# A change to a kernel

A Trainium2 kernel in Tile. Each change is traced through the code before it is run; then its result is given, and at the end why.

## The inputs

From the reference program:

~~~python
D_MODEL = 1024
BATCH = 1
SEQ = 512
DEPTH = 2
DEC_BATCH = 8
DEC_SEQ = 4
PAST_LEN = 2048
PAGE_SIZE = 128
N_EVEN = (DEPTH + 1) // 2
N_ODD = DEPTH // 2
MIX_HALF = D_MODEL // 2
GLA_HEADS = 4
GLA_DV = MIX_HALF // GLA_HEADS
GLA_DK = GLA_DV // 2
GLA_RANK = 16
GLA_TAU = 16.0
GLA_CHUNK = 64
FOX_HEADS = 4
FOX_DH = MIX_HALF // FOX_HEADS
FOX_BLOCK = 128
FOX_BIAS_LO = 3.0
FOX_BIAS_HI = 9.0
POOL_WINDOWS = (2, 4, 8, 16)
POOL_GROUPS = 4
POOL_GC = D_MODEL // POOL_GROUPS
POOL_BUF = 15
D_FF = 4 * D_MODEL
EPS = 1e-6
IN_SIZES = (GLA_HEADS * GLA_DK, GLA_HEADS * GLA_DK, GLA_HEADS * GLA_DV, GLA_RANK, GLA_HEADS * GLA_DV,
            FOX_HEADS * FOX_DH, FOX_HEADS * FOX_DH, FOX_HEADS * FOX_DH, FOX_HEADS)
IN_COLS = sum(IN_SIZES)
kernel_name = "gla_fox_pool_hybrid_step"
_drawn_inputs = setup_inputs
def setup_inputs(seed: int = 0) -> dict:
    key = jax.random.key(seed)
    ks = jax.random.split(key, 24)
    n_pages = PAST_LEN // PAGE_SIZE
    n_pool = (DEC_BATCH * n_pages * 5) // 4
    nrm = lambda k, s: jax.random.normal(k, s, jnp.float32)
    page_table = jax.random.permutation(ks[0], n_pool)[:DEC_BATCH * n_pages].reshape(
        DEC_BATCH, n_pages).astype(jnp.int32)
    head_bias = jnp.linspace(FOX_BIAS_LO, FOX_BIAS_HI, FOX_HEADS).astype(jnp.float32)
    return {
        "x_prompt": nrm(ks[1], (BATCH, SEQ, D_MODEL)),
        "x_sample": nrm(ks[2], (DEC_BATCH, DEC_SEQ, D_MODEL)),
        "cache_fox_k": nrm(ks[3], (N_EVEN, n_pool, PAGE_SIZE, FOX_HEADS, FOX_DH)),
        "cache_fox_v": nrm(ks[4], (N_EVEN, n_pool, PAGE_SIZE, FOX_HEADS, FOX_DH)),
        "cache_fox_logf": jax.nn.log_sigmoid(
            head_bias + 0.5 * nrm(ks[5], (N_EVEN, n_pool, PAGE_SIZE, FOX_HEADS))),
        "state_gla": 0.5 * nrm(ks[6], (N_EVEN, DEC_BATCH, GLA_HEADS, GLA_DK, GLA_DV)),
        "state_pool": nrm(ks[7], (N_ODD, DEC_BATCH, POOL_BUF, D_MODEL)),
        "page_table": page_table,
        "norm_mix": 1.0 + 0.1 * nrm(ks[8], (DEPTH, D_MODEL)),
        "norm_mlp": 1.0 + 0.1 * nrm(ks[9], (DEPTH, D_MODEL)),
        "norm_final": 1.0 + 0.1 * nrm(ks[10], (D_MODEL,)),
        "w_in_even": nrm(ks[11], (N_EVEN, D_MODEL, IN_COLS)) * D_MODEL ** -0.5,
        "w_gate_up": nrm(ks[12], (N_EVEN, GLA_RANK, GLA_HEADS * GLA_DK)) * GLA_RANK ** -0.5,
        "b_gate": 0.1 * nrm(ks[13], (N_EVEN, GLA_HEADS * GLA_DK)),
        "gla_norm": 1.0 + 0.1 * nrm(ks[14], (N_EVEN, GLA_DV)),
        "b_forget": head_bias + 0.3 * nrm(ks[15], (N_EVEN, FOX_HEADS)),
        "w_out_even": nrm(ks[16], (N_EVEN, D_MODEL, D_MODEL)) * D_MODEL ** -0.5,
        "w_pool": nrm(ks[17], (N_ODD, POOL_GROUPS, POOL_GC, POOL_GC)) * POOL_GC ** -0.5,
        "pool_scale": 1.0 + 0.1 * nrm(ks[18], (N_ODD, D_MODEL)),
        "w_mlp_up": nrm(ks[19], (DEPTH, D_MODEL, D_FF)) * D_MODEL ** -0.5,
        "w_mlp_down": nrm(ks[20], (DEPTH, D_FF, D_MODEL)) * D_FF ** -0.5,
    }
def setup_inputs(seed=0):
    import zlib
    import numpy as np
    out = dict(_drawn_inputs(seed))
    spreads = {}
    factors = {}
    for name, (base, spread) in spreads.items():
        noise = np.random.default_rng([zlib.crc32(name.encode()), seed]).standard_normal(out[name].shape)
        drawn = base * np.exp(spread * noise) if base else spread * noise
        out[name] = __import__('jax').numpy.asarray(drawn.astype(out[name].dtype))
    for name, factor in factors.items():
        out[name] = (out[name] * factor).astype(out[name].dtype)
    return out
~~~

## The kernel

This version passes the check below. Parts that the changes do not touch are left out, as marked.

~~~python
import contextlib
import numpy as np
import concourse.bass as bass
import concourse.tile as tile
from concourse import mybir
F32 = mybir.dt.float32
F32R = mybir.dt.float32r
BF16 = mybir.dt.bfloat16
I32 = mybir.dt.int32
U32 = mybir.dt.uint32
AF = mybir.ActivationFunctionType
ALU = mybir.AluOpType
AX = mybir.AxisListType
P = 128
D = 1024
KT = D // P
NP_TOK = 512
NB = 8
NQ = 4
NS = NB * NQ
T = NP_TOK + NS
HT = T // 2
TW = T + NS
HW = TW // 2
PAGES = 16
# ... lines 26 to 34 left out
_C = {}
def _consts():
    parts = []
    at = 0
# ... lines 39 to 60 left out
    row = (i % 32)[:, None]
# ... lines 62 to 74 left out
class Builder:
# ... lines 76 to 78 left out
    def c(self, name, rows=P):
        at, n = _C[name]
        return self.cst[0:rows, at : at + n]
    def ld(self, out, in_):
        return self.nc.sync.dma_start(out, in_)
    def st(self, out, in_):
        return self.nc.gpsimd.dma_start(out, in_)
    def pages(self, dst, src, b, jg):
        for i in range(4):
            at = b * PAGES + jg * 4 + i
            eng = self.nc.gpsimd if i == 3 else self.nc.sync
            last = self.last_page.get(i == 3)
# ... lines 91 to 94 left out
    def tmp(self, shape, name, dt=F32):
        return self.ptmp.tile(shape, dt, name=name, tag="tmp")
    def hbuf(self, shape, name, dt=F32):
        return self.pbig.tile(shape, dt, name=name, tag="h")
    def bank(self, name, tag="s1"):
        if self.ps1 is None:
            return self.two(name)[:, 0, :]
        return self.ps1.tile([P, 512], F32, name=name, tag=tag, bufs={"s1": 3, "sc": 1}[tag])
    def two(self, name, pool=None):
        self.turn += 1
        pool = pool or (self.ps2 if self.ps1 is not None or self.turn % 2 else self.ps3)
        return pool.tile([P, 2, 512], F32, name=name, tag="mm")
# ... lines 107 to 113 left out
        for _ in range(3):
# ... lines 115 to 127 left out
    def norm_begin(self, ni, cut=False):
        self.xh, self.xl = self.split_tiles(f"x{ni}", cut)
        self.acc = self.tmp([P, T], f"acc{ni}")
    def norm_tile(self, ni, k, add=None):
# ... lines 132 to 144 left out
    def norm_pair(self, ni, i, half, add=None, split=True):
        nc = self.nc
        hs = slice(half * HT, half * HT + HT)
# ... lines 148 to 164 left out
    def norm_half(self, ni, half, pool):
        nc = self.nc
        ts = [(at, min(P, HT - at)) for at in range(0, HT, P)]
        nb = self.two(f"nb{ni}_{half}", pool)
        acc = self.accs.pop((ni, half))
        ms = self.psm.tile([P, 8], F32, name=f"ms{ni}_{half}", tag="ms")
        nc.vector.memset(ms, 1.0)
        for i, (at, n) in enumerate(ts):
            for j in range(2):
                nc.tensor.matmul(
                    nb[0:n, 1, i : i + 1], acc[:, j, at : at + n], self.c("ones")[:, 0:1], start=(j == 0), stop=(j == 1)
                )
        nc.vector.tensor_scalar(ms[:, 0:2], nb[:, 1, 0:2], 1.0 / D, EPS, op0=ALU.mult, op1=ALU.add)
        n = ts[2][1]
        nc.vector.tensor_scalar(ms[0:n, 2:3], nb[0:n, 1, 2:3], 1.0 / D, EPS, op0=ALU.mult, op1=ALU.add)
        r = self.rsqrt(ms[:, 0:3], 3, f"rs{ni}_{half}")
        self.spread(nb[:, 0, :], r, ts)
        return nb[:, 0, 0:HT]
    def inv_rms(self, ni, ts):
        nc = self.nc
        ps = self.bank(f"ssq{ni}_{ts[0]}")
        c = len(ts)
        ms = self.psm.tile([P, 8], F32, name=f"ms{ni}_{ts[0]}", tag="ms")
        if ts[-1][1] < P:
            nc.vector.memset(ms, 1.0)
        for i, (at, n) in enumerate(ts):
            nc.tensor.matmul(ps[0:n, i : i + 1], self.acc[:, at : at + n], self.c("ones")[:, 0:1], start=True, stop=True)
        full = sum(n == P for _, n in ts)
        nc.vector.tensor_scalar(ms[:, 0:full], ps[:, 0:full], 1.0 / D, EPS, op0=ALU.mult, op1=ALU.add)
        if full < c:
            n = ts[-1][1]
            nc.vector.tensor_scalar(ms[0:n, full:c], ps[0:n, full:c], 1.0 / D, EPS, op0=ALU.mult, op1=ALU.add)
        r = self.rsqrt(ms[:, 0:c], c, f"rs{ni}_{ts[0]}")
        return r
    def spread(self, out, r, ts, at0=0):
        for i, (at, n) in enumerate(ts):
            self.nc.tensor.matmul(
                out[:, at - at0 : at - at0 + n], r[0:n, i : i + 1].to_broadcast([n, P]), self.c("ident")[0:n, 0:n], start=True, stop=True
            )
    def norm_end(self, ni):
# ... lines 205 to 214 stand in the diff
        raw = self.pbig.tile([P, 1024], F32, name="w_" + name, tag="raw")
        self.ld(raw, src)
        hi, lo = out or (self.pbig.tile([P, 1024], F32R, name=f"w{j}_{name}", tag="w" + j) for j in "hl")
        nc.scalar.activation(hi, raw, AF.Copy)
        (sub or nc.vector).tensor_tensor(lo, raw, hi.bitcast(F32), op=ALU.subtract)
        return (hi.rearrange("p (k c) -> p k c", k=kt), lo.rearrange("p (k c) -> p k c", k=kt))
    def dense(self, ps, hi, lo, xh, xl, kts, cols, width=HT, m=P, halves=(0, 1), first=True, last=True):
        nc = self.nc
        n = len(kts)
        for i, (wk, xk) in enumerate(kts):
            for j, (w, x) in enumerate(((hi, xh), (hi, xl), (lo, xh))):
                for half in halves:
                    nc.tensor.matmul(
                        ps[0:m, half, 0:width],
                        w[:, wk, cols],
                        x[xk][:, half * width : (half + 1) * width],
                        start=(first and i == 0 and j == 0),
                        stop=(last and i == n - 1 and j == 2),
                    )
    def build(self):
        tc = self.tc
        with (
            tc.tile_pool(name="pc", bufs=1) as self.pc,
            tc.tile_pool(name="pA", bufs=1) as self.pA,
            tc.tile_pool(name="psm", bufs=2) as self.psm,
            tc.tile_pool(name="ptmp", bufs=6) as self.ptmp,
            tc.tile_pool(name="pbig", bufs=1) as pbig,
            tc.tile_pool(name="pd", bufs=1, space=bass.MemoryType.DRAM) as self.pd,
            tc.tile_pool(name="ps2", bufs=2, space=bass.MemoryType.PSUM) as self.ps2,
        ):
            bufs = {"raw": 3, "wh": 2, "wl": 2, "kv": 3, "h": 8}
            class Big:
                def tile(self, shape, dt, name, tag):
                    return pbig.tile(shape, dt, name=name, tag=tag, bufs=bufs[tag])
            self.pbig = Big()
            self.turn = 0
            self.accs = {}
            with (
                tc.tile_pool(name="pt", bufs=1) as self.patt,
                tc.tile_pool(name="ps1", bufs=4, space=bass.MemoryType.PSUM) as self.ps1,
# ... lines 255 to 257 left out
            self.ps1 = None
            with (
                tc.tile_pool(name="pw", bufs=1) as self.pw,
                tc.tile_pool(name="ps3", bufs=2, space=bass.MemoryType.PSUM) as self.ps3,
# ... lines 262 to 267 left out
    def start(self):
        nc, a = self.nc, self.a
        self.X = [self.hbuf([P, 4, T], f"xa{i}") for i in range(2)]
        self.cst = self.pc.tile([P, CONSTS.shape[1]], F32, name="cst")
        self.sml = self.pc.tile([P, 52], F32, name="sml")
        self.wg = self.patt.tile([16, 256], F32, name="wg")
        self.pt = self.pc.tile([1, P], I32, name="pt")
        self.idx = self.pc.tile([P, 1], I32, name="idx")
        wrf = self.tmp([P, KT, 36], "wrf")
# ... lines 277 to 282 stand in the diff
        self.gnorm = self.sml[:, 48:49]
        self.bgate = self.sml[:, 49:51]
        self.bforget = self.sml[:, 51:52]
        self.rfh = self.tmp([P, KT, 36], "rfh", F32R)
        self.rfl = self.tmp([P, KT, 36], "rfl", F32R)
# ... lines 288 to 295 stand in the diff
        allk = [(k, k) for k in range(KT)]
        full = slice(0, P)
        hp = self.tc.high_priority
        def piece(i):
            return self.weights(a["w_in"][i], f"in{i}")
        def proj(w, name):
            ps = self.two(name)
            self.dense(ps, w[0], w[1], self.xh, self.xl, allk, full)
            return ps
        def evac(dst, ps, scale=None):
            d2 = dst.rearrange("p (a n) -> p a n", a=2)
            if scale is None:
                nc.vector.tensor_tensor(d2, ps[:, :, 0:HT], self.rb2, op=ALU.mult)
            else:
                nc.vector.scalar_tensor_tensor(d2, ps[:, :, 0:HT], scale, self.rb2, op0=ALU.mult, op1=ALU.mult)
        la = self.patt.tile([P, 2, T], F32, name="la")
        F = self.patt.tile([36, T], F32, name="F")
        def gates(rf):
            z = self.hbuf([P, 3, T], "z")
            nc.gpsimd.memset(z[:, 2, :], 0.0)
            for p in range(2):
                pz = self.two(f"pz{p}")
                for half in range(2):
                    nc.tensor.matmul(
                        pz[:, half, 0:HT], self.wg[:, p * P : (p + 1) * P], rf[0:16, half * HT : (half + 1) * HT], start=True, stop=True
                    )
                nc.scalar.activation(
                    z[:, p, :].rearrange("p (a n) -> p a n", a=2), pz[:, :, 0:HT], AF.Identity, bias=self.bgate[:, p : p + 1]
                )
            nc.scalar.activation(z[32:36, 2, :], rf[32:36, :], AF.Identity, bias=self.bforget[32:36, :])
# ... lines 326 to 335 left out
            self.st(o["logfT"], z[32:36, 2, :])
# ... lines 337 to 344 left out
            nc.vector.tensor_tensor_scan(
                F[32:36, NP_TOK:T], self.c("maskG")[32:36, NP_TOK:T], z[32:36, 2, NP_TOK:T], 0.0, op0=ALU.mult, op1=ALU.add
            )
        def past_decay(S):
            lg = self.tmp([P, 512], "lg")
# ... lines 350 to 352 left out
            sc = self.tmp([P, 512], "sc")
            nc.vector.tensor_tensor_scan(sc, self.c("maskG")[:, 0:512], lg, 0.0, op0=ALU.mult, op1=ALU.add)
            tot = self.psm.tile([P, 4], F32, name="tot", tag="tot")
            nc.vector.tensor_copy(tot, sc.rearrange("p (h t) -> p h t", h=4)[:, :, P - 1])
            ps = self.bank("suf")
            nc.tensor.matmul(ps[:, 0:4], self.c("cross"), tot, start=True, stop=True)
            suf = self.psm.tile([P, 4], F32, name="suf", tag="suf")
            nc.vector.tensor_copy(suf, ps[:, 0:4])
            for h in range(4):
                sl = slice(h * P, (h + 1) * P)
                nc.vector.scalar_tensor_tensor(sc[:, sl], sc[:, sl], suf[:, h : h + 1], lg[:, sl], op0=ALU.add, op1=ALU.subtract)
            rd = self.pd.tile([4, P, P], F32, name="rd")
            self.st(rd.rearrange("h r t -> r h t"), sc.rearrange("r (h t) -> r h t", h=4))
            for h in range(4):
# ... lines 367 to 380 stand in the diff
                if b == 0:
                    st["ps"] = self.bank(f"sc{jg}", "sc")
                for h in range(4):
                    nc.tensor.matmul(
                        st["ps"][32 * h : 32 * h + 32, :],
                        QZ[:, h, b * 32 : b * 32 + 32],
                        kt[:, :, h * P : (h + 1) * P],
                        start=(b == 0),
                        stop=(b == NB - 1),
                    )
                if b == NB - 1:
                    sl = S[:, jg * 512 : (jg + 1) * 512]
                    nc.vector.tensor_tensor(sl, sl, st["ps"], op=ALU.add)
# ... lines 394 to 401 stand in the diff
                nc.tensor.transpose(ps[:, t * P : (t + 1) * P], vT[:, t * P : (t + 1) * P], self.c("ident"))
            nc.scalar.activation(v[:, :, h * P : (h + 1) * P], ps.rearrange("p (t n) -> p t n", t=4), AF.Copy)
            ps = self.bank(f"vts{name}{h}")
            nc.tensor.transpose(ps[0:NS, 0:P], vT[:, NP_TOK:T], self.c("ident"))
            nc.scalar.activation(vs[:, h * P : (h + 1) * P], ps[0:NS, 0:P], AF.Copy)
        def scores_new():
            ps = self.bank("snew")
            for h in range(4):
                nc.tensor.matmul(ps[32 * h : 32 * h + 32, 0:NS], qbT[:, h, NP_TOK:T], kbT[:, h, NP_TOK:T], start=True, stop=True)
            pf = self.bank("fnew")
            nc.tensor.matmul(pf[:, 0:NS], self.c("e4")[32:36, :], F[32:36, NP_TOK:T], start=True, stop=True)
            fnw = self.psm.tile([P, NS], F32, name="fnw", tag="fnw")
            nc.vector.tensor_copy(fnw, pf[:, 0:NS])
            nc.vector.tensor_tensor(fnw, ps[:, 0:NS], fnw, op=ALU.subtract)
            nc.gpsimd.memset(S[:, PAGES * P :], BIG)
            nc.vector.copy_predicated(S[:, PAGES * P :], self.c("fn").bitcast(U32), fnw)
        def fox_bias(h):
            pf = self.bank(f"fb{h}")
            nc.tensor.matmul(pf, self.c("ident")[32:36, 32 + h : 33 + h].to_broadcast([4, P]), F[32:36, 0:NP_TOK], start=True, stop=True)
            fb = self.tmp([P, NP_TOK], f"fb{h}")
            nc.scalar.activation(fb, pf, AF.Copy)
            return fb
        def fox_block(h, i, fb):
            n = (i + 1) * P
            dg = slice(i * P, n)
            ps = self.bank(f"fs{h}_{i}")
            nc.tensor.matmul(ps[:, 0:n], qbT[:, h, dg], kbT[:, h, 0:n], start=True, stop=False)
            nc.tensor.matmul(ps[:, dg], identb, latterb, start=False, stop=True)
            s = self.tmp([P, NP_TOK], f"s{h}_{i}")
            nc.vector.tensor_tensor(s[:, 0:n], ps[:, 0:n], fb[:, 0:n], op=ALU.subtract)
            st = self.psm.tile([P, 4], F32, name=f"st{h}_{i}", tag="st", bufs=4)
            nc.vector.tensor_reduce(st[:, 0:1], s[:, 0:n], op=ALU.max, axis=AX.X, negate=True)
            nc.scalar.activation(s[:, 0:n], s[:, 0:n], AF.Exp, bias=st[:, 0:1], accum_out=st[:, 1:2])
            nc.vector.reciprocal(st[:, 2:3], st[:, 1:2])
            nc.vector.tensor_scalar(s[:, 0:n], s[:, 0:n], st[:, 2:3], None, op0=ALU.mult)
            return s
# ... lines 438 to 448 left out
        def sample_softmax():
            sm = self.psm.tile([P, 12], F32, name="smx", tag="smx")
            cut = [slice(512 * i, 512 * i + 512 if i < 3 else PAGES * P + NS) for i in range(4)]
# ... lines 452 to 455 left out
            for i in range(4):
                nc.scalar.activation(S[:, cut[i]], S[:, cut[i]], AF.Exp, bias=sm[:, 1:2], accum_out=sm[:, 8 + i : 9 + i])
            nc.vector.tensor_reduce(sm[:, 2:3], sm[:, 8:12], op=ALU.add, axis=AX.X)
            nc.vector.reciprocal(sm[:, 3:4], sm[:, 2:3])
            for jg in range(4):
                nc.vector.tensor_scalar(S[:, cut[jg]], S[:, cut[jg]], sm[:, 3:4], None, op0=ALU.mult)
                ps = self.bank(f"pts{jg}")
                for i in range(4):
                    j = jg * 4 + i
                    nc.tensor.transpose(ps[:, i * P : (i + 1) * P], S[:, j * P : (j + 1) * P], self.c("ident"))
                nc.scalar.activation(S[:, jg * 512 : (jg + 1) * 512], ps, AF.Copy)
            ps = self.bank("ptn")
            nc.tensor.transpose(ps[0:NS, 0:P], S[:, PAGES * P :], self.c("ident"))
            PTn = self.psm.tile([NS, P], F32, name="PTn", tag="PTn", bufs=1)
            nc.scalar.activation(PTn, ps[0:NS, 0:P], AF.Copy)
            return PTn
        def pv(b, jg, st={}):
            bi = b % 4
            vt = kv.pop(("v", jg, b))
            with hp():
                if bi == 0 and jg == 0:
                    st["ps"] = self.bank(f"pv{b}", "sc")
                    nc.tensor.matmul(st["ps"], zb, self.cst.bitcast(BF16)[:, 0:512], start=True, stop=False)
                ps = st["ps"]
                for i in range(4):
                    for h in range(4):
                        nc.tensor.matmul(
                            ps[32 * h : 32 * h + NQ, bi * P : (bi + 1) * P],
                            S[:, (jg * 4 + i) * P + 32 * h + 4 * b : (jg * 4 + i) * P + 32 * h + 4 * b + 4],
                            vt[:, i, h * P : (h + 1) * P],
# ... lines 486 to 501 stand in the diff
                        for i in range(4):
                            nc.tensor.transpose(pt[:, i * P : (i + 1) * P], ob[:, i, :], self.c("ident"))
                        src = pt.rearrange("p (i h x) -> p h i x", i=4, h=4)[:, :, :, 0:NQ]
                        cs = slice(NP_TOK + 16 * (b // 4), NP_TOK + 16 * (b // 4) + 16)
                        hi = fh[:, :, cs].rearrange("p h (i q) -> p h i q", q=NQ)
                        lo = fl[:, :, cs].rearrange("p h (i q) -> p h i q", q=NQ)
                        nc.scalar.activation(hi, src, AF.Copy)
                        nc.vector.tensor_tensor(lo, src, hi.bitcast(F32), op=ALU.subtract)
        vq = [(b, jg) for b in range(NB) for jg in range(4)]
        def some_v(n):
            for _ in range(min(n, len(vq))):
                pv(*vq.pop(0))
                ahead()
        ssq = self.psm.tile([P, 17], F32, name="ssq", tag="ssq")
        dec = self.patt.tile([P, 2, 12], F32, name="dec")
        keep = {}
        def gla_prep(p):
            b = la[:, p, :]
            bp = b[:, 0:NP_TOK]
            q, k = qk[:, p, :], qk[:, 2 + p, :]
            nc.scalar.activation(dec[:, p, 0:4], bp.rearrange("p (t n) -> p t n", n=P)[:, :, P - 1], AF.Exp)
            nc.scalar.activation(dec[:, p, 4:12], b[:, NP_TOK:T].rearrange("p (t n) -> p t n", n=NQ)[:, :, NQ - 1], AF.Exp)
            G2 = self.hbuf([P, 4, T], f"G2_{p}")
            for lo_, hi_, B, mid, end in ((0, NP_TOK, 8, 3, 128), (NP_TOK, T, 4, 1, 4)):
                v = b[:, lo_:hi_].rearrange("p (t n) -> p t n", n=end)
                ref = v[:, :, end - 1 : end].to_broadcast([P, (hi_ - lo_) // end, end])
                g = G2[:, 3, lo_:hi_].rearrange("p (t n) -> p t n", n=end)
                nc.gpsimd.tensor_tensor(g, ref, v, op=ALU.subtract)
                v = b[:, lo_:hi_].rearrange("p (t n) -> p t n", n=B)
                ref = v[:, :, mid : mid + 1].to_broadcast([P, (hi_ - lo_) // B, B])
                g = G2[:, 1, lo_:hi_].rearrange("p (t n) -> p t n", n=B)
                nc.gpsimd.tensor_tensor(g, v, ref, op=ALU.subtract)
            nc.scalar.activation(G2[:, 0, :], G2[:, 1, :], AF.Exp, scale=-1.0)
            nc.scalar.activation(G2[:, 1, :], G2[:, 1, :], AF.Exp)
            nc.scalar.activation(G2[:, 2, :], b, AF.Exp)
# ... lines 537 to 539 left out
            QG = self.tmp([P, 2, 288], f"QG{p}")
            nc.gpsimd.memset(QG, 0.0)
            for h in range(2):
                rs = slice(64 * h, 64 * h + 64)
# ... lines 544 to 547 left out
            G1 = self.hbuf([P, 4, NP_TOK], f"G1_{p}")
# ... lines 549 to 555 left out
            nc.scalar.activation(G1, G1, AF.Exp)
            for lv, B in enumerate((128, 64, 32, 16)):
                H = B // 2
                g = G1[:, lv, :].rearrange("p (t n) -> p t n", n=B)
                for src, sl in ((k, slice(0, H)), (q, slice(H, B))):
                    v = src[:, 0:NP_TOK].rearrange("p (t n) -> p t n", n=B)
                    nc.vector.tensor_tensor(g[:, :, sl], g[:, :, sl], v[:, :, sl], op=ALU.mult)
            keep[p] = (G1, G2, QG)
        def gla_pair(p):
            G1, G2, QG = keep[p]
            S0 = self.patt.tile([P, NB, P], F32, name=f"S0_{p}", tag="s0")
            self.ld(S0, a["stG"][:, p])
            ps = self.bank(f"kh{p}")
            for t in range(4):
                nc.tensor.transpose(ps[:, t * P : (t + 1) * P], G2[:, 3, t * P : (t + 1) * P], self.c("ident"))
            kh = self.tmp([P, 4, P], f"kh{p}")
            nc.scalar.activation(kh, ps.rearrange("p (t n) -> p t n", t=4), AF.Copy)
            ps = self.bank(f"khs{p}")
            nc.tensor.transpose(ps[0:NS, 0:P], G2[:, 3, NP_TOK:T], self.c("ident"))
            khs = self.psm.tile([NS, P], F32, name=f"khs{p}", tag="khs")
            nc.scalar.activation(khs, ps[0:NS, 0:P], AF.Copy)
            St = self.psm.tile([P, 4, P], F32, name=f"St{p}", tag="St", bufs=1)
            for t in range(4):
                ps = self.bank(f"su{p}_{t}")
                for h in range(2):
                    hh = 2 * p + h
                    nc.tensor.matmul(
                        ps[64 * h : 64 * h + 64, 0:P], kh[:, t, 64 * h : 64 * h + 64], va[:, t, hh * P : (hh + 1) * P], start=True, stop=True
                    )
                if t == 0:
                    nc.vector.tensor_copy(St[:, 0, :], ps[:, 0:P])
                else:
                    nc.vector.scalar_tensor_tensor(
# ... lines 589 to 630 stand in the diff
                    nc.scalar.activation(At[h][rr, :, cc], pv4[rr, :, cc], AF.Copy)
# ... lines 632 to 661 stand in the diff
                out = ps[32 * hh : 32 * hh + 32, 0:P]
                nc.tensor.matmul(out, As[:, h, :], vas[:, hh * P : (hh + 1) * P], start=True, stop=False)
                for b in range(NB):
                    nc.tensor.matmul(out, QG[:, h, b * 32 : b * 32 + 32], S0[:, b, :], start=False, stop=(b == NB - 1))
            half = slice(64 * p, 64 * p + 64)
            nc.scalar.activation(os_[half, :], ps[half, 0:P], AF.Copy)
            junk = self.psm.tile([P, P], F32, name=f"jks{p}", tag="junk", bufs=1)
            nc.scalar.activation(junk[half, :], ps[half, 0:P], AF.Square, accum_out=ssq[half, 16:17])
            for bh in range(2):
                kz = self.tmp([NS, 4, P], f"kz{p}_{bh}")
                nc.vector.tensor_tensor(
                    kz,
                    khs.unsqueeze(1).to_broadcast([NS, 4, P]),
                    self.c("bm", NS)[:, 4 * bh : 4 * bh + 4].unsqueeze(2).to_broadcast([NS, 4, P]),
                    op=ALU.mult,
                )
                ps = self.bank(f"sn{p}_{bh}")
                for bi in range(4):
                    for h in range(2):
                        hh = 2 * p + h
                        nc.tensor.matmul(
                            ps[64 * h : 64 * h + 64, bi * P : (bi + 1) * P],
                            kz[:, bi, 64 * h : 64 * h + 64],
                            vas[:, hh * P : (hh + 1) * P],
# ... lines 686 to 688 left out
                for bi in range(4):
                    b = 4 * bh + bi
                    nc.vector.scalar_tensor_tensor(
                        S0[:, b, :], S0[:, b, :], dec[:, p, 4 + b : 5 + b], ps[:, bi * P : (bi + 1) * P], op0=ALU.mult, op1=ALU.add
                    )
            self.st(o["glaS"][:, p], S0)
        def gla_norm():
            nc.vector.tensor_scalar(ssq, ssq, 1.0 / P, EPS, op0=ALU.mult, op1=ALU.add)
            r = self.rsqrt(ssq, 17, "rg")
            nc.vector.tensor_scalar(os_, os_, r[:, 16:17], None, op0=ALU.mult)
            oT = self.hbuf([P, 4, T], "oT")
            ps = self.bank("ost")
            nc.tensor.transpose(ps[:, 0:P], os_, self.c("ident"))
            nc.scalar.activation(oT[:, :, NP_TOK:T], ps[:, 0:P].rearrange("p (h n) -> p h n", h=4), AF.Copy, scale=gnh)
            for hh in range(4):
                ps = self.bank(f"ot{hh}")
                for t in range(4):
                    blk = o_sb[:, t, hh * P : (hh + 1) * P]
                    nc.vector.tensor_scalar(blk, blk, r[:, t * 4 + hh : t * 4 + hh + 1], None, op0=ALU.mult)
# ... lines 708 to 732 stand in the diff
        va = self.hbuf([P, 4, 512], "va")
        vas = self.patt.tile([NS, 512], F32, name="vas")
# ... lines 735 to 745 stand in the diff
                vT = self.tmp([P, T], f"vaT{h}")
                evac(vT, proj(w, f"pva{h}"))
                values(vT, h, va, vas, "a")
        gates(rf)
        kbT = self.hbuf([P, 4, T], "kbT")
        for h in range(4):
# ... lines 752 to 765 stand in the diff
            PTn = sample_softmax()
        zb, identb, latterb = (self.pc.tile([P, P], BF16, name=n) for n in ("zb", "identb", "latterb"))
        nc.gpsimd.memset(zb, 0.0)
        nc.gpsimd.tensor_copy(identb, self.c("ident"))
        nc.gpsimd.tensor_copy(latterb, self.c("latter"))
# ... lines 771 to 799 stand in the diff
            th = self.tmp([P, T], f"th{h}")
# ... lines 801 to 808 stand in the diff
            nc.vector.tensor_tensor(gl[:, h, :], oT[:, h, :], gh.bitcast(F32)[:, h, :], op=ALU.subtract)
        self.oh = [(gh if k < 4 else fh)[:, k % 4, :] for k in range(KT)]
        self.ol = [(gl if k < 4 else fl)[:, k % 4, :] for k in range(KT)]
    def out_proj(self):
        a = self.a
        self.X = [self.hbuf([P, 4, T], f"xb{i}") for i in range(2)]
        for i in range(2):
            self.ld(self.X[i], a["xT"][:, 4 * i : 4 * i + 4, :])
        self.norm_begin(1)
        for ot in range(KT):
            hi, lo = self.weights(a["w_out"][ot], f"out{ot}")
            ps = self.two(f"po{ot}")
            self.dense(ps, hi, lo, self.oh, self.ol, [(k % KT, k % KT) for k in range(4, 4 + KT)], slice(0, P))
            self.residual(ot, ps)
            self.norm_tile(1, ot)
    def residual(self, k, ps):
        x2 = self.x(k).rearrange("p (a n) -> p a n", a=2)
        self.nc.vector.tensor_tensor(x2, ps[:, :, 0:HT], x2, op=ALU.add)
    def up(self, l, c, begun=()):
        nc, a = self.nc, self.a
        if l == 0:
            hh, hl = ([t[:, f, :] for f in range(4)] for t in (self.hbuf([P, 4, T], f"h{j}{l}_{c}", F32R) for j in "hl"))
        else:
            t = self.pA.tile([P, KT, TW], F32R, name=f"hid{l}_{c}", tag="xh" if c % 2 == 0 else "xl")
            hh, hl = ([t[:, f + at, 0:T] for f in range(4)] for at in (0, 4))
        for f in range(4):
            if f < len(begun):
                ps = begun[f]
            else:
                hi, lo = self.weights(a["w_up"][l, 4 * c + f], f"u{l}_{c}_{f}")
                ps = self.two(f"pu{l}_{c}_{f}")
                self.dense(ps, hi, lo, self.xh, self.xl, [(k, k) for k in range(KT)], slice(0, P))
            if l == 0 and c == 0 and f == 0:
                with self.tc.high_priority():
                    self.norm_end(1)
# ... lines 844 to 851 left out
    def down(self, l, c, then=None):
        hh, hl = self.hid.pop(c)
# ... lines 854 to 868 left out
    def last_down(self, l):
        hh, hl = self.hid.pop(7)
        held = {}
        def pair(i, half, pool=None):
# ... lines 873 to 877 left out
            hs = slice(half * HT, half * HT + HT)
# ... lines 879 to 884 left out
    def dense_row(self, out, hi, lo, xh, xl, kts, cols, sl, first=True, last=True):
# ... lines 886 to 891 left out
    def pool(self):
        nc, a, o = self.nc, self.a, self.o
        hp = self.tc.high_priority
# ... lines 895 to 907 left out
        xh, xl = self.wide
# ... lines 909 to 919 left out
        rb = self.pA.tile([P, TW], F32, name="rb2", tag="rb")
# ... lines 921 to 934 left out
        def unit(g, half):
# ... lines 936 to 939 left out
            t = self.pbig.tile([P, 3, 2, PAD + HT + NS], F32, name=f"Z{g}_{half}", tag="kv")
# ... lines 941 to 950 left out
            hs = slice(half * HT, half * HT + HT)
# ... lines 952 to 1000 left out
        self.xh, self.xl = n2
# ... lines 1002 to 1004 left out
        self.xh, self.xl = n3
# ... lines 1006 to 1025 left out
        last = slice(T - 47, T)
# ... lines 1027 to 1031 left out
        self.rb2 = rb3.rearrange("p (a n) -> p a n", a=2)
        return [pu for _, pu in begun]
    def final(self):
        nc, o = self.nc, self.o
        ni = 4
# ... lines 1037 to 1039 left out
        for half, order in enumerate(((0, 1, 2, 3), (2, 3, 0, 1))):
            hs = slice(half * HT, half * HT + HT)
# ... lines 1042 to 1047 left out
            with self.tc.high_priority():
                pr = self.norm_half(ni, half, None)
                rb = self.tmp([P, HT], f"rbf{half}")
# ... lines 1051 to 1060 left out
def _layout(i):
# ... lines 1062 to 1065 left out
    w_in = f("w_in_even")[0]
    starts = [s0 + P * j for s0, n in ((1552, 4), (2064, 4), (2576, 4), (0, 2), (256, 2), (512, 4), (1040, 4)) for j in range(n)]
    rf = np.zeros((D, 36), np.float32)
# ... lines 1069 to 1119 left out
def _results(g):
# ... lines 1121 to 1125 left out
    gs = g["glaS"].reshape(2, 64, 2, NB, P).transpose(3, 2, 0, 1, 4).reshape(1, NB, 4, 64, P)
    pn = g["poolNew"].transpose(2, 1, 0).reshape(47, D)
    ps = np.concatenate([g["poolOld"], pn[15:].reshape(NB, NQ, D)], axis=1)
# ... lines 1129 to 1148 left out
~~~

## The check

Each version is built for the chip and then run in the instruction-level simulator with its race detector on. The run must end, and the outputs must be finite and agree with the reference within bounds. A version can fail by a data race, a semaphore race, a deadlock, NaN or inf, wrong values, a read of memory that it has not written, or a refusal by the build. The simulator fills memory that was never written with NaN and refuses most reads of bytes that still belong to an earlier tile. Tile gives a tile its slot at its first write; tiles of one tag take their slots in the order in which the code first writes them, while other ready work may be reordered; a deadlock over slots is found when the kernel is built.

## Change 1, to the kernel above

~~~diff
--- before.py
+++ after.py
@@ -205,10 +205,17 @@
         nc = self.nc
         ts = [(t * P, min(P, T - t * P)) for t in range(5)]
         r = self.inv_rms(ni, ts)
-        flat = self.two(f"rb{ni}").rearrange("p a n -> p (a n)")
-        self.spread(flat, r, ts)
         rb = self.pA.tile([P, TW], F32, name=f"rb{ni}", tag="rb")
-        nc.scalar.activation(rb[:, 0:T], flat[:, 0:T], AF.Copy)
+        if self.ps1 is None:
+            flat = self.two(f"rb{ni}").rearrange("p a n -> p (a n)")
+            self.spread(flat, r, ts)
+            nc.scalar.activation(rb[:, 0:T], flat[:, 0:T], AF.Copy)
+        else:
+            for i, part in enumerate((ts[0:4], ts[4:])):
+                at, n = part[0][0], sum(n for _, n in part)
+                ps = self.bank(f"rb{ni}_{i}")
+                self.spread(ps, r[:, 4 * i :], part, at)
+                nc.scalar.activation(rb[:, at : at + n], ps[:, 0:n], AF.Copy)
         self.rb2 = rb[:, 0:T].rearrange("p (a n) -> p a n", a=2)
     def weights(self, src, name, kt=KT, out=None, sub=None):
         nc = self.nc
@@ -277,6 +284,8 @@
         self.ld(self.sml, a["smalls"])
         self.ld(wrf, a["w_rf"])
         for k in range(KT):
+            if k == 2:
+                self.w0 = self.weights(a["w_in"][0], "in0")
             self.ld(self.x(k), a["xT"][:, k, :])
         self.gain = self.sml[:, 0:40].rearrange("p (n k) -> p n k", k=8)
         self.pscale = self.sml[:, 40:48]
@@ -288,8 +297,12 @@
         nc.scalar.activation(self.rfh, wrf, AF.Copy)
         nc.vector.tensor_tensor(self.rfl, wrf, self.rfh.bitcast(F32), op=ALU.subtract)
         self.norm_begin(0)
+        self.ps_rf, self.ps_q0 = self.two("ps_rf"), self.two("pq0")
         for k in range(KT):
             self.norm_tile(0, k, add=nc.vector if k % 2 else nc.gpsimd)
+            kw = dict(first=(k == 0), last=(k == KT - 1))
+            self.dense(self.ps_rf, self.rfh, self.rfl, self.xh, self.xl, [(k, k)], slice(0, 36), m=36, **kw)
+            self.dense(self.ps_q0, *self.w0, self.xh, self.xl, [(k, k)], slice(0, P), **kw)
     def attention(self):
         nc, a, o = self.nc, self.a, self.o
         fs = 128 ** -0.5
@@ -367,14 +380,14 @@
                 src = rd[h].rearrange("(b j) t -> b (j t)", b=NB).unsqueeze(1).to_broadcast([NB, NQ, PAGES * P])
                 self.st(S[32 * h : 32 * h + 32, 0 : PAGES * P], src)
         kv = {}
-        def load(which, jg, b):
-            t = self.pbig.tile([P, 4, 512], F32, name=f"{which}{jg}_{b}", tag="kv")
+        def load(which, jg, b, tag):
+            t = self.pbig.tile([P, 4, 512], F32, name=f"{which}{jg}_{b}", tag=tag)
             self.pages(t, a["kT" if which == "k" else "v"], b, jg)
             kv[which, jg, b] = t
         loads = [("k", jg, b) for jg in range(4) for b in range(NB)] + [("v", jg, b) for b in range(NB) for jg in range(4)]
-        def ahead(n=1):
+        def ahead(n=1, tag="kv"):
             for _ in range(min(n, len(loads))):
-                load(*loads.pop(0))
+                load(*loads.pop(0), tag)
         def scores(jg, b, st={}):
             kt = kv.pop(("k", jg, b))
             with hp():
@@ -394,8 +407,10 @@
         kq = [(jg, b) for jg in range(4) for b in range(NB)]
         def some_k(n):
             for _ in range(min(n, len(kq))):
-                scores(*kq.pop(0))
-                ahead()
+                jg, b = kq.pop(0)
+                scores(jg, b)
+                if jg or b not in (3, 4):
+                    ahead()
         def values(vT, h, v, vs, name):
             ps = self.bank(f"vt{name}{h}")
             for t in range(4):
@@ -486,16 +501,17 @@
                             start=False,
                             stop=False,
                         )
-                if jg == 3:
-                    for h in range(4):
-                        nc.tensor.matmul(
-                            ps[32 * h : 32 * h + NQ, bi * P : (bi + 1) * P],
-                            PTn[:, 32 * h + 4 * b : 32 * h + 4 * b + 4],
-                            vbs[:, h * P : (h + 1) * P],
-                            start=False,
-                            stop=(bi == 3),
-                        )
-                    if bi == 3:
+                if jg == 3 and bi == 3:
+                    for i in range(4):
+                        for h in range(4):
+                            nc.tensor.matmul(
+                                ps[32 * h : 32 * h + NQ, i * P : (i + 1) * P],
+                                PTn[:, 32 * h + 4 * (b - 3 + i) : 32 * h + 4 * (b - 3 + i) + 4],
+                                vbs[:, h * P : (h + 1) * P],
+                                start=False,
+                                stop=(i == 3),
+                            )
+                    if True:
                         ob = self.pbig.tile([P, 4, P], F32, name=f"ob{b}", tag="raw")
                         nc.scalar.activation(ob, ps.rearrange("p (i n) -> p i n", i=4), AF.Copy)
                         pt = self.bank(f"obt{b}")
@@ -589,42 +605,36 @@
                         St[:, t, :], St[:, t - 1, :], dec[:, p, t : t + 1], ps[:, 0:P], op0=ALU.mult, op1=ALU.add
                     )
             self.st(o["glaP"][:, p, :], St[:, 3, :])
-            pd = self.two(f"pd{p}")
-            pb = self.two(f"pb{p}")
             At = [self.tmp([P, 4, P], f"At{p}_{h}") for h in range(2)]
             for h in range(2):
                 rs = slice(64 * h, 64 * h + 64)
                 nc.gpsimd.memset(At[h], 0.0)
+                pd, pb = self.bank(f"pd{p}_{h}"), self.bank(f"pb{p}_{h}")
                 for t in range(4):
                     for i in range(4):
                         at = slice(t * P + 32 * i, t * P + 32 * i + 32)
                         for lv, (l, r) in enumerate(((G1[rs, 2, at], G1[rs, 2, at]), (G1[rs, 3, at], G1[rs, 3, at]), (G2[rs, 0, at], G2[rs, 1, at]))):
-                            nc.tensor.matmul(
-                                pd[32 * i : 32 * i + 32, h, lv * P + t * 32 : lv * P + t * 32 + 32], l, r, start=True, stop=True
-                            )
+                            nc.tensor.matmul(pd[32 * i : 32 * i + 32, lv * P + t * 32 : lv * P + t * 32 + 32], l, r, start=True, stop=True)
                     at = t * P
-                    nc.tensor.matmul(
-                        pb[0:64, h, at + 64 : at + P], G1[rs, 0, at : at + 64], G1[rs, 0, at + 64 : at + P], start=True, stop=True
-                    )
+                    nc.tensor.matmul(pb[0:64, at + 64 : at + P], G1[rs, 0, at : at + 64], G1[rs, 0, at + 64 : at + P], start=True, stop=True)
                     for c2 in range(2):
                         at2 = at + 64 * c2
                         nc.tensor.matmul(
-                            pb[64 * c2 : 64 * c2 + 32, h, at2 + 32 : at2 + 64],
+                            pb[64 * c2 : 64 * c2 + 32, at2 + 32 : at2 + 64],
                             G1[rs, 1, at2 : at2 + 32],
                             G1[rs, 1, at2 + 32 : at2 + 64],
                             start=True,
                             stop=True,
                         )
-            for h in range(2):
                 dc = self.psm.tile([P, 4, 32], F32, name=f"dc{p}_{h}", tag="dc")
                 nc.gpsimd.memset(dc, 0.0)
                 for lv, m in enumerate(("m32", "m16", "m8")):
                     nc.vector.copy_predicated(
                         dc,
                         self.c(m).bitcast(U32).unsqueeze(1).to_broadcast([P, 4, 32]),
-                        pd[:, h, lv * P : (lv + 1) * P].rearrange("p (t n) -> p t n", t=4),
+                        pd[:, lv * P : (lv + 1) * P].rearrange("p (t n) -> p t n", t=4),
                     )
-                pv4 = pb[:, h, :].rearrange("p (t n) -> p t n", t=4)
+                pv4 = pb.rearrange("p (t n) -> p t n", t=4)
                 nc.scalar.activation(At[h][0:64, :, 64:128], pv4[0:64, :, 64:128], AF.Copy)
                 for c2 in range(2):
                     rr, cc = slice(64 * c2, 64 * c2 + 32), slice(64 * c2 + 32, 64 * c2 + 64)
@@ -632,30 +642,26 @@
                 for i in range(4):
                     ii = slice(32 * i, 32 * i + 32)
                     nc.vector.tensor_copy(At[h][ii, :, ii], dc[ii, :, :])
-            po = self.two(f"go{p}")
-            pof = po.rearrange("p a (t n) -> p a t n", t=4)
-            for t in range(4):
-                for h in range(2):
-                    rs = slice(64 * h, 64 * h + 64)
-                    hh = 2 * p + h
-                    vs = va[:, t, hh * P : (hh + 1) * P]
-                    out = pof[:, h, t, :]
-                    nc.tensor.matmul(out, At[h][:, t, :], vs, start=True, stop=(t == 0))
-                    if t:
-                        nc.tensor.matmul(out, G2[rs, 2, t * P : (t + 1) * P], St[rs, t - 1, :], start=False, stop=True)
-            for t in range(4):
-                nc.scalar.activation(o_sb[:, t, 2 * p * P : (2 * p + 2) * P].rearrange("p (h n) -> p h n", h=2), pof[:, :, t, :], AF.Copy)
-                for h in range(2):
-                    hh = 2 * p + h
-                    junk = self.psm.tile([P, P], F32, name=f"jk{p}{t}{h}", tag="junk", bufs=1)
-                    nc.scalar.activation(junk, pof[:, h, t, :], AF.Square, accum_out=ssq[:, t * 4 + hh : t * 4 + hh + 1])
-            pa = self.two(f"pas{p}")
             for h in range(2):
                 rs = slice(64 * h, 64 * h + 64)
-                nc.tensor.matmul(pa[0:NS, h, 0:32], G2[rs, 0, NP_TOK:T], G2[rs, 1, NP_TOK:T], start=True, stop=True)
+                hh = 2 * p + h
+                hs = slice(hh * P, (hh + 1) * P)
+                po = self.bank(f"go{p}_{h}").rearrange("p (t n) -> p t n", t=4)
+                for t in range(4):
+                    nc.tensor.matmul(po[:, t, :], At[h][:, t, :], va[:, t, hs], start=True, stop=(t == 0))
+                    if t:
+                        nc.tensor.matmul(po[:, t, :], G2[rs, 2, t * P : (t + 1) * P], St[rs, t - 1, :], start=False, stop=True)
+                nc.scalar.activation(o_sb[:, :, hs], po, AF.Copy)
+                for t in range(4):
+                    junk = self.psm.tile([P, P], F32, name=f"jk{p}{t}{h}", tag="junk", bufs=1)
+                    nc.scalar.activation(junk, po[:, t, :], AF.Square, accum_out=ssq[:, t * 4 + hh : t * 4 + hh + 1])
+            pa = self.bank(f"pas{p}")[:, 0:64].rearrange("p (h n) -> p h n", h=2)
+            for h in range(2):
+                rs = slice(64 * h, 64 * h + 64)
+                nc.tensor.matmul(pa[0:NS, h, :], G2[rs, 0, NP_TOK:T], G2[rs, 1, NP_TOK:T], start=True, stop=True)
             As = self.psm.tile([NS, 2, 32], F32, name=f"As{p}", tag="As", bufs=1)
             nc.vector.memset(As, 0.0)
-            nc.vector.copy_predicated(As, self.c("gs", NS).bitcast(U32).unsqueeze(1).to_broadcast([NS, 2, 32]), pa[0:NS, :, 0:32])
+            nc.vector.copy_predicated(As, self.c("gs", NS).bitcast(U32).unsqueeze(1).to_broadcast([NS, 2, 32]), pa[0:NS])
             ps = self.bank(f"gso{p}")
             for h in range(2):
                 hh = 2 * p + h
@@ -708,25 +714,32 @@
                     nc.tensor.transpose(ps[:, t * P : (t + 1) * P], blk, self.c("ident"))
                 nc.scalar.activation(oT[:, hh, 0:NP_TOK], ps, AF.Copy, scale=gnh)
             return oT
-        ps = self.two("ps_rf")
-        self.dense(ps, self.rfh, self.rfl, self.xh, self.xl, allk, slice(0, 36), m=36)
-        w = piece(0)
+        rf = self.tmp([36, T], "rf")
+        rf2 = rf.rearrange("p (a n) -> p a n", a=2)
+        nc.scalar.activation(rf2, self.ps_rf[0:36, :, 0:HT], AF.Copy)
         self.ld(self.cst, a["consts"])
         self.ld(self.wg, a["w_gate"])
         self.ld(self.pt, a["pt_row"])
         self.ld(self.idx, a["pt_col"])
-        self.norm_end(0)
-        rf = self.tmp([36, T], "rf")
-        nc.vector.tensor_tensor(rf.rearrange("p (a n) -> p a n", a=2), ps[0:36, :, 0:HT], self.rb2[0:36], op=ALU.mult)
         qbT = self.hbuf([P, 4, T], "qbT")
-        for h in range(4):
-            evac(qbT[:, h, :], proj(w if h == 0 else piece(h), f"pq{h}"), fs)
+        q2 = qbT[:, 0, :].rearrange("p (a n) -> p a n", a=2)
+        nc.scalar.activation(q2, self.ps_q0[:, :, 0:HT], AF.Copy)
+        p1 = proj(piece(1), "pq1")
+        with hp():
+            self.norm_end(0)
+        evac(qbT[:, 1, :], p1, fs)
+        for h in range(2, 4):
+            evac(qbT[:, h, :], proj(piece(h), f"pq{h}"), fs)
+            if h == 2:
+                nc.vector.tensor_tensor(rf2, rf2, self.rb2[0:36], op=ALU.mult)
+                nc.vector.scalar_tensor_tensor(q2, q2, fs, self.rb2, op0=ALU.mult, op1=ALU.mult)
         QZ = self.patt.tile([P, 4, 288], F32, name="QZ")
         nc.gpsimd.memset(QZ, 0.0)
         nc.vector.tensor_copy(
             QZ.rearrange("p h (b x) -> p h b x", x=36)[:, :, :, 0:NQ], qbT[:, :, NP_TOK:T].rearrange("p h (b q) -> p h b q", q=NQ)
         )
         ahead(3)
+        ahead(2, "h")
         S = self.hbuf([P, PAGES * P + NS], "S")
         past_decay(S)
         qk = self.hbuf([P, 4, T], "qk")
@@ -735,11 +748,13 @@
         gnh = self.pc.tile([P, 1], F32, name="gnh")
         nc.vector.tensor_scalar(gnh, self.gnorm, 0.5, None, op0=ALU.mult)
         os_ = self.psm.tile([P, P], F32, name="os", tag="os", bufs=1)
-        def gla_inputs(p):
+        def gla_inputs(p, then=None):
             for i in (p, 2 + p):
                 w = piece(12 + i)
                 some_k(2)
                 evac(qk[:, i, :], proj(w, f"pqk{i}"), 64 ** -0.5 if i < 2 else None)
+            if then:
+                then()
             for h in (2 * p, 2 * p + 1):
                 w = piece(16 + h)
                 some_k(2)
@@ -752,14 +767,12 @@
             w = piece(4 + h)
             some_k(2)
             evac(kbT[:, h, :], proj(w, f"pk{h}"))
-        self.st(o["fkT"], kbT)
         with hp():
             scores_new()
         gla_inputs(0)
         gla_prep(0)
         o_sb = self.hbuf([P, 4, 512], "o_sb")
-        gla_inputs(1)
-        gla_pair(0)
+        gla_inputs(1, lambda: gla_pair(0))
         gla_prep(1)
         some_k(8)
         with hp():
@@ -771,29 +784,23 @@
         vb = self.hbuf([P, 4, 512], "vb")
         vbs = self.patt.tile([NS, 512], F32, name="vbs")
         for h in range(4):
+            if h == 1:
+                gla_pair(1)
             w = piece(8 + h)
             vT = self.tmp([P, T], f"vbT{h}")
             evac(vT, proj(w, f"pv{h}"))
             values(vT, h, vb, vbs, "b")
-            some_v(1)
+            some_v(2)
+        self.st(o["fkT"], kbT)
         self.st(o["fv"], vb)
         self.st(o["fvs"], vbs)
-        gla_pair(1)
         oT = gla_norm()
         fh, fl = (self.hbuf([P, 4, T], "f" + j, F32R) for j in "hl")
         fox = []
         def fox_next(lag=2):
             while len(fox) > lag:
                 fox_values(*fox.pop(0))
-        for h in range(4):
-            fb = fox_bias(h)
-            for i in range(4):
-                fox.append((h, i, fox_block(h, i, fb)))
-                fox_next()
-                if i % 2:
-                    some_v(1)
-            if h == 3:
-                fox_next(0)
+        def gate(h):
             w = piece(20 + h)
             ga = self.tmp([P, T], f"ga{h}")
             evac(ga, proj(w, f"pg{h}"))
@@ -801,8 +808,18 @@
             nc.scalar.activation(th, ga, AF.Tanh, scale=0.5)
             nc.vector.scalar_tensor_tensor(ga, th, 1.0, ga, op0=ALU.add, op1=ALU.mult)
             nc.gpsimd.tensor_tensor(oT[:, h, :], oT[:, h, :], ga, op=ALU.mult)
+        for h in range(4):
+            fb = fox_bias(h)
+            for i in range(4):
+                fox.append((h, i, fox_block(h, i, fb)))
+                fox_next()
+                some_v(1)
+            if h < 2:
+                gate(h)
             some_v(2)
-        some_v(32)
+        fox_next(0)
+        gate(2)
+        gate(3)
         gh, gl = (self.hbuf([P, 4, T], "g" + j, F32R) for j in "hl")
         for h in range(4):
             nc.scalar.activation(gh[:, h, :], oT[:, h, :], AF.Copy)
~~~

### Trace

1. The hunks, in order.
- `norm_end`: while `ps1` is open, `spread` goes to two "s1" banks instead of one "mm" tile.
- `start`: `w0` loaded at k == 2 (tags raw, wh, wl); `ps_rf` and `ps_q0` take both "mm" slots of `ps2` and accumulate per k.
- `load`, `ahead`: tag argument. `some_k` skips two prefetches.
- `pv`: the `PTn`/`vbs` matmuls gather at jg == 3, bi == 3.
- `gla_pair`: `pd`, `pb`, `po` become one bank per head; `pa` becomes 64 columns of one bank for both heads.
- Main body: `rf` and `q2` copied raw and scaled later; `ahead(2, "h")`; `gla_pair` calls, the `fkT` store, `some_v` counts and `gate` moved.

2. `norm_end`. T = 544, `ts` ends with (512, 32). Part 0: at 0, n 512, `r[:, 0:]`. Part 1: at 512, n 32, `r[:, 4:]` column 0, output columns `at - at0` = 0:32. With the `inv_rms` bank that makes three "s1" tiles against bufs 3. `self.cst` is loaded before `norm_end(0)` in code order. `rb[:, 0:T]` is fully written.

3. Early groups. `ps_rf` and `ps_q0` are separate live tiles, so separate banks; each half has `start` at k = 0, j = 0 and `stop` at k = 7. Is "mm" exhausted? `p1` needs a slot; the copies into `rf2` and `q2` free both and wait on no `rb`. `norm_end(0)` takes no "mm". `evac` of `p1` comes after `self.rb2` is set. `rf2` and `q2` are scaled at h == 2, ahead of the `QZ` copy and `gates(rf)`. `piece(1)` takes the second wh/wl slot; `piece(2)` follows the last read of `w0`.

4. Key pages. 64 loads in all. Before any score: k0_0..2 on "kv", k0_3..4 on "h". Score (0,0) loads k0_5, (0,1) k0_6, (0,2) k0_7; (0,3) and (0,4) load nothing; (0,5) loads k1_0. "kv" holds at most three. Loads after all 32 scores: 5 + 30 = 35, so v0_0, v1_0, v2_0 are in flight as before. `some_k` count: 8 + 8 + 8 + 8 = 32.

5. Tag "h", 8 slots, in code order: xa0, xa1, qbT, two key tiles, S, qk, va make 8. xa0/xa1 are last read by `norm_tile(0, ·)`, so z and kbT can follow. The key tiles end at scores (0,3), (0,4), in trips h = 1 and h = 2 of the kbT loop. kbT is first written at h = 0 and takes an xa slot. Live later: qbT, S, qk, va, kbT, G2_0, G1_0, o_sb = 8. `gla_pair(0)` ends G1_0 and G2_0 before `gla_prep(1)` takes G2_1 and G1_1: 8 again.

6. `vb` is then a ninth tile, first written in `values(vT, 0, vb, ...)` at h = 0. `qk` is last read in `gla_prep(1)`, so its slot frees. `gla_pair(1)` ends G1_1, G2_1, va. oT, fh, fl bring the count to qbT, S, kbT, o_sb, vb, oT, fh, fl = 8 at most; `o_sb` ends in `gla_norm`. No cycle over slots appears.

7. `some_v` count: 4·2 = 8, then per h 4 + 2 = 6, 24 in all: 32. `pv` number 16 (b = 3, jg = 3) is the first to read `vbs`, `fh`, `fl`; it falls in the fox loop (calls 15 to 20 at h = 1). `vbs` is complete after the vb loop and `fh` is bound. Columns: b = 3 gives `4*(b-3+i)` = 0..12, b = 7 gives 16..28, matching `i * P`. The first eight `pv` calls read only S and `vt`. The zero matmul with `start=True` sets the bits of the whole "sc" bank; all others add.

8. `pd`, `pb` per head. Within one h all matmuls read `rs` = partitions 64h..64h+64, one row tile. `pd` columns reach 2·128 + 96 + 32 = 384. Does head 1 reuse head 0's bank unguarded? `pd{p}_1` is a new tile whose slot waits for the release of the earlier tile, which follows its readers. Every matmul has `start=True, stop=True`, so cleared bits cost nothing.

9. `po` per head. The K = 128 matmul followed by the K = 64 matmul into the same output stood in the same bank in the passing code too, and the pair is one group: t starts, adds, stops before t + 1 starts. What is new is trip order: the K = 64 add of t is followed by the full-array start of t + 1 in the same bank, which for h = 0 in the old order had the head-1 pair between. The Trainium skill, "PSUM — Partial Sum Buffer", names the collision for different row tiles of one tiling mode; these two differ in mode, so that statement does not convict them. `o_sb[:, :, hs]` and `po` are both [128, 4, 128].

10. `pa`. New lines: `pa = self.bank(f"pas{p}")[:, 0:64].rearrange("p (h n) -> p h n", h=2)` and `nc.tensor.matmul(pa[0:NS, h, :], G2[rs, 0, NP_TOK:T], G2[rs, 1, NP_TOK:T], start=True, stop=True)`. h = 0: operands on partitions 0..63, output partitions 0..31, columns 0..31. h = 1: operands on partitions 64..127, output partitions 0..31, columns 32..63. The Trainium skill, "TensorE: Matmul & The Clock Gate", states that the row tile follows the operands' start partition, and that matmuls in distinct row groups run concurrently. These are row tiles 0 and 64 of the same 64-row mode, back to back.

11. Do they share a bank and quadrant? Before, `pa[0:NS, h, 0:32]` of a `two` tile put each h in its own bank. Now both lie in one bank, quadrant 0. Is there a wait between them? They write disjoint columns and neither reads the other's output; Tile gives two TensorE instructions queue order only, which does not cover different row tiles. `memset(As)` and `copy_predicated` come after both. The Trainium skill, "PSUM — Partial Sum Buffer", states that two such TensorE writes into one bank and quadrant collide, raising the error at four or more fp32 columns; here each writes 32. This is a PSUM bank conflict, first in `gla_pair(0)`, again at p = 1.

12. The rest. "tmp" (6 slots): at `gla_pair(0)` QG0, kh, At0, At1, kz0, kz1 fit, as `vaT2` now comes after; at `gla_pair(1)` `vbT0` is already consumed. `gate(2)`, `gate(3)` write `oT` before `gh` reads it. `kbT` is not rewritten before its later store. Lines of `pages`, `gates` and `fox_values` are left out.

13. Weighing. Slot counts in steps 3 to 6 and 12 close, indices in steps 2, 4, 7 close. The one fault is the pair of unordered row-tile writes into bank `pas{p}`, present on every schedule since no line separates them. A slot deadlock in omitted lines ranks below it. The forecast is a failure by PSUM bank conflict.

Verdict before the run: it fails with a data race (chance of passing: 17 in 100).

### Result

The version failed with a data race.

~~~text
PsumBankConflict: PSUM bank conflict (core 0): PE WRITE(pas0_1763) and the earlier PE WRITE(pas0_1763) both use PSUM bank 5, partitions 0-31, and nothing orders them: the earlier instruction is PE instruction #1035 and engine PE is only synchronized with PE instructions through #1022. PSUM collision: two Tensor Engine matmuls from different row tiles (stationary operands at SBUF partitions 0 and 64, tiling mode 64x32) write the same PSUM bank quadrant (partitions 0-31 and 0-31) without ordering. The PE array runs different row tiles of one tiling mode concurrently; on trn2 this is NRT error 1004 (PSUM_COLLISION) at 4 or more fp32 columns per matmul and silently wrong sums at 1-2 columns.
Prior Instruction I-1764 :  PE Matmult out=[dt.float32@pas0_1763_set:[[512, 32], [1, 32]]] in=[dt.float32@G2_0_1329_set+1056:[[2176, 64], [1, 32]], dt.float32@G2_0_1329_set+512:[[2176, 64], [1, 32]]] start_tensor_calc=True stop_tensor_calc=True tile_size=(64, 32) tile_position=(0, 0) 
Current Instruction I-1765 :  PE Matmult out=[dt.float32@pas0_1763_set+32:[[512, 32], [1, 32]]] in=[dt.float32@G2_0_1329_set+140320:[[2176, 64], [1, 32]], dt.float32@G2_0_1329_set+139776:[[2176, 64], [1, 32]]] start_tensor_calc=True stop_tensor_calc=True tile_size=(64, 32) tile_position=(64, 0)  update:S[PE_49]+=2
~~~

## Trying a fix

Step 11 found this fault. I-1764 (tile_position (0, 0), columns 0..31) and I-1765 (tile_position (64, 0), columns 32..63) both write pas0_1763, bank 5, partitions 0-31; PE #1035 is unordered. A repair must give each head its own bank.

~~~diff
--- before.py
+++ after.py
@@ -656,11 +656,12 @@
                     junk = self.psm.tile([P, P], F32, name=f"jk{p}{t}{h}", tag="junk", bufs=1)
                     nc.scalar.activation(junk, po[:, t, :], AF.Square, accum_out=ssq[:, t * 4 + hh : t * 4 + hh + 1])
-            pa = self.bank(f"pas{p}")[:, 0:64].rearrange("p (h n) -> p h n", h=2)
+            pa = [self.bank(f"pas{p}_{h}") for h in range(2)]
             for h in range(2):
                 rs = slice(64 * h, 64 * h + 64)
-                nc.tensor.matmul(pa[0:NS, h, :], G2[rs, 0, NP_TOK:T], G2[rs, 1, NP_TOK:T], start=True, stop=True)
+                nc.tensor.matmul(pa[h][0:NS, 0:32], G2[rs, 0, NP_TOK:T], G2[rs, 1, NP_TOK:T], start=True, stop=True)
             As = self.psm.tile([NS, 2, 32], F32, name=f"As{p}", tag="As", bufs=1)
             nc.vector.memset(As, 0.0)
-            nc.vector.copy_predicated(As, self.c("gs", NS).bitcast(U32).unsqueeze(1).to_broadcast([NS, 2, 32]), pa[0:NS])
+            for h in range(2):
+                nc.vector.copy_predicated(As[:, h, :], self.c("gs", NS).bitcast(U32), pa[h][0:NS, 0:32])
             ps = self.bank(f"gso{p}")
             for h in range(2):
~~~

Two live tiles never share a bank, so the row tiles at 0 and 64 no longer meet. Tag "s1" has three slots; the two new tiles wait only for earlier banks that have readers, and gso takes a third. The masks and columns match As. No other printed group mixes row tiles of one mode in a bank. The remaining risk is a fault in later code, such as the moved pv work, that the stop hid. Chance of passing: 80 in 100.

The patched version passed the check.

The patched version passed, in the simulator only, not on a chip. The patch cures the fault at both values of `p`. It gives up the shared `pas` bank and the single masked copy: one more "s1" tile and one more `copy_predicated` per pair. "A repair must give each head its own bank" is too strong: a real wait between the two matmuls would also order them. The check asked for no mending elsewhere.

## Why change 1 failed

The deciding rule stands in the Trainium skill, "PSUM — Partial Sum Buffer": different row tiles of one tiling mode may not write one bank and quadrant at the same time, disjoint columns included. Before the change `pa[0:NS, h, 0:32]` of a `two` tile gave each head its own bank. A chip would be harmed too: at 32 fp32 columns per matmul that page gives error 1004 (not run on a chip).

The trace in hindsight. Steps 10 and 11 decided it and hold; the repeat at p = 1 was not reached in the failing run. Step 5 is false in its first count: it lists `qk` and `va` at their `tile()` calls, but a slot is given at the first write, and both are first written in `gla_inputs(0)`, after `z` and `kbT`. In the printed lines the first eight "h" tiles are xa0, xa1, qbT, the two key tiles, S, z and kbT; the conclusion that the slots suffice stands. Step 7 slips in two details: `pv` number 16 writes `fh` and `fl` and does not read `fl`, and the first `pv` call also reads `zb` and `self.cst`. The patched version differs only in the `pa` lines and their masked copy, so its pass shows that the slots of steps 3 to 6 and 12 suffice, and it settles the `po` doubt of step 9 in the simulator; that doubt is not settled for the chip. Step 5 rested on left-out lines for the last readers of xa0 and xa1, and step 12 for `gates`, `pages` and `fox_values`.

To carry over. When a change packs per-head matmul outputs from two PSUM banks into columns of one bank, check the start partitions of each matmul's operands: row tiles 0 and 64 of one tiling mode writing the same bank and quadrant with no wait between them collide even on disjoint columns.
